# A change to a kernel

A Trainium2 kernel in Tile. Each change is traced through the code before it is run; then its result is given, and at the end why.

## The inputs

From the reference program:

~~~python
D_MODEL = 1024
BATCH = 1
SEQ = 512
DEPTH = 1
N_MIXERS = 2
RMS_EPS = 1e-6
MLA_HEADS = 8
QK_NOPE_DIM = 128
QK_ROPE_DIM = 64
V_HEAD_DIM = 128
Q_LORA_RANK = 384
KV_LORA_RANK = 256
ROPE_THETA = 10000.0
Q_BLOCK = 128
MLA_WIDTH = MLA_HEADS * V_HEAD_DIM
MLA_QK_DIM = QK_NOPE_DIM + QK_ROPE_DIM
MLA_IN_WIDTH = Q_LORA_RANK + KV_LORA_RANK + QK_ROPE_DIM + MLA_WIDTH
HYENA_WIDTH = D_MODEL
HYENA_ORDER = 2
SHORT_CONV = 3
POS_EMB_DIM = 33
POS_BANDS = (POS_EMB_DIM - 1) // 2
FILTER_HIDDEN = 64
N_DIRS = 2
DECAY_TARGET = 1e-2
FAST_DECAY_PCT = 0.3
SLOW_DECAY_PCT = 1.5
MIN_DECAY = math.log(DECAY_TARGET) / SLOW_DECAY_PCT
MAX_DECAY = math.log(DECAY_TARGET) / FAST_DECAY_PCT
FILTER_OUT_GAIN = 0.05
HYENA_IN_WIDTH = (HYENA_ORDER + 1) * HYENA_WIDTH + HYENA_WIDTH
GLA_HEADS = 4
GLA_DK = D_MODEL // 2
GLA_DV = D_MODEL
GLA_GATE_RANK = 16
GLA_TAU = 16.0
GLA_CHUNK = 64
DSA_HEADS = 8
DSA_HEAD_DIM = 128
DSA_LATENT = 256
IDX_HEADS = 8
IDX_DIM = 64
DSA_TOPK = 256
def setup_inputs(seed=0):
    out = dict(first_inputs(seed))
    for name, value in second_inputs(seed + 1).items():
        if name != "x":
            out[name + "_2"] = value
    return out
def setup_inputs(seed=0):
    import zlib
    import numpy as np
    out = dict(_drawn_inputs(seed))
    spreads = {}
    factors = {'l0_norm': 8.0,
     'l0_q_norm': 8.0,
     'l0_kv_norm': 8.0,
     'final_norm': 10.643,
     'gla_w_gate_up_2': 3.104,
     'gla_b_gate_2': 8.0,
     'gla_norm_g_2': 19.182,
     'dsa_kv_norm_g_2': 4.52,
     'norm2_g_2': 8.96}
    for name, (base, spread) in spreads.items():
        noise = np.random.default_rng([zlib.crc32(name.encode()), seed]).standard_normal(out[name].shape)
        drawn = base * np.exp(spread * noise) if base else spread * noise
        out[name] = __import__('jax').numpy.asarray(drawn.astype(out[name].dtype))
    for name, factor in factors.items():
        out[name] = (out[name] * factor).astype(out[name].dtype)
    return out
~~~

## The kernel

This version passes the check below. Parts that the changes do not touch are left out, as marked.

~~~python
import math
from contextlib import ExitStack
import numpy as np
import concourse.bass as bass
import concourse.tile as tile
from concourse import mybir
F32 = mybir.dt.float32
F32R = mybir.dt.float32r
I32 = mybir.dt.int32
U32 = mybir.dt.uint32
AF = mybir.ActivationFunctionType
OP = mybir.AluOpType
AX = mybir.AxisListType
PSUM = bass.MemoryType.PSUM
S = 512
D = 1024
KD = D // 128
EPS = 1e-6
NEG = -3.0e38
MARK = -3.4e38
BIG = -1.0e30
TD = 384
NE = 16384
NA = 29
POOL_U = (3,)
POOL_A = True
LAG = 20
ZB, RT = (0, 1, 7), (1.5, 1.1)
PAIRS = ((0, 1, 16), (1, 1, 8), (2, 1, 5), (3, 1, 4), (4, 1, 3), (5, 3, 2), (8, 8, 1))
VEC = {}
# ... lines 31 to 35 left out
NVEC = _n
class Build:
    def __init__(self, tc, ins, out, dbg=None, upto=9):
        self.tc, self.nc, self.i, self.out = tc, tc.nc, ins, out
        self.dbg = dbg or {}
        self.upto = upto
        self.late, self.after = [], []
    def t(self, pool, shape, tag, dt=F32, bufs=None, name=None):
        kw = {} if bufs is None else {"bufs": bufs}
        return pool.tile(list(shape), dt, name=name or tag, tag=tag, **kw)
    def bank(self, name="bank"):
        return self.ps.tile([128, 512], F32, name=name, tag="bank")
    def s2(self, dt=F32, shape=(128, 512), name="s2"):
        return self.sb.tile(list(shape), dt, name=name, tag="s2", bufs=8)
    def col(self, shape=(128, 1), dt=F32):
        return self.cp.tile(list(shape), dt, name="col", tag="col", bufs=24)
    def two_halves(self, name):
        t = [self.xp.tile([128, 2, 8, 256], F32R, name=f"{name}{n}", tag="X") for n in range(2)]
        return [t[0][:, 0], t[1][:, 0]], [t[0][:, 1], t[1][:, 1]]
    def vec(self, name, j):
        c = VEC[name] + j
        return self.vecs[:, c:c + 1]
    def split(self, hi, lo, src, pool=False):
        nc = self.nc
        nc.scalar.activation(hi, src, AF.Copy)
        e = nc.gpsimd if pool else nc.vector
        e.tensor_tensor(lo, src, hi.bitcast(F32), op=OP.subtract)
    def mm3(self, ps, wh, wl, ah, al, first, last):
        mm = self.nc.tensor.matmul
        mm(ps, wh, ah, start=first, stop=False)
        mm(ps, wh, al, start=False, stop=False)
        mm(ps, wl, ah, start=False, stop=last)
    def wraw(self, ap, shape):
        raw = self.ab.tile([128] + list(shape), F32, name="wr", tag="wr", bufs=2)
        self.nc.sync.dma_start(out=raw, in_=ap)
        return raw
    def wload(self, ap, shape, pool=False, raw=None):
        if raw is None:
            raw = self.wraw(ap, shape)
        hi = self.ab.tile([128] + list(shape), F32R, name="wh", tag="wh", bufs=3)
        lo = self.ab.tile([128] + list(shape), F32R, name="wl", tag="wl", bufs=3)
        self.split(hi, lo, raw, pool)
        return hi, lo
    def rsqrt(self, ps, scale, eps_col):
        nc = self.nc
        w = ps.shape[1]
        sd = self.s2(name="sd")[:, :w]
        nc.scalar.activation(sd, ps, AF.Sqrt, bias=eps_col, scale=scale)
        r = self.s2(name="rstd")[:, :w]
        nc.vector.reciprocal(r, sd)
        return r
    def square_sum(self, n):
        nc, acc, ps, held = self.nc, [], self.bank(), []
        def product(x, hs, start, stop, to=None):
            to = self.late if to is None else to
            to.append(lambda: nc.tensor.matmul(ps[:, hs], self.ones, x, start=start, stop=stop))
        def add(j, sq, hs=slice(0, 512)):
            self.late += held
            held.clear()
# ... lines 95 to 110 left out
    def run_late(self, k):
        if k in (2, 5):
            for _ in range((len(self.late) + 1) // 2 if k == 2 else len(self.late)):
                self.late.pop(0)()
    def proj_halves(self, W, hi, lo, evict):
# ... lines 116 to 118 left out
        for j, hss in steps:
# ... lines 120 to 129 left out
            evict(j, hs, ps[:, hs])
    def proj_units(self, W, c0, n, hi, lo, evict, kt=KD, pool=False, raw=None, halves=0):
        ws = [self.wload(W[c0 + j], [kt, 128], pool) for j in range(halves)]
        pss = [self.bank() for _ in ws]
# ... lines 134 to 153 left out
    def proj(self, *a, **k):
        for _ in self.proj_units(*a, **k):
            pass
    def flush(self):
        late, self.late = self.late, []
        for f in late:
            f()
    def save(self, name, ap):
        if name in self.dbg:
            self.nc.sync.dma_start(out=self.dbg[name], in_=ap)
    def run(self):
        tc, nc = self.tc, self.nc
        with ExitStack() as es:
            self.es = es
            es.enter_context(tc.manual_schedule(engines={mybir.EngineType.PE}))
            pool = lambda name, **k: es.enter_context(tc.tile_pool(name=name, reuse_waits="tile", **k))
# ... lines 170 to 173 left out
            self.sb_pool = tc.tile_pool(name="sb", bufs=1, side="right", reuse_waits="tile")
            self.sb = self.sb_pool.__enter__()
            self.consts()
            with tc.tile_pool(name="pa", bufs=1, reuse_waits="tile") as self.pa:
# ... lines 178 to 180 left out
            with tc.tile_pool(name="pb", bufs=1, reuse_waits="tile") as self.pb:
# ... lines 182 to 184 left out
            with tc.tile_pool(name="pc", bufs=1, reuse_waits="tile") as self.pc:
                self.phase_c(x3)
    def big(self, dt=F32, name="X"):
        return self.xp.tile([128, 8, 512], dt, name=name, tag="X")
    def consts(self):
        nc, i = self.nc, self.i
        c = self.cp
        self.vecs = c.tile([128, NVEC], F32, name="vecs")
        nc.sync.dma_start(out=self.vecs, in_=i["vecs"])
        self.ones = c.tile([128, 128], F32, name="ones")
        nc.vector.memset(self.ones, 1.0)
        self.eps = c.tile([128, 1], F32, name="eps")
        nc.vector.memset(self.eps, EPS)
        self.eps2 = c.tile([128, 1], F32, name="eps2")
        nc.vector.memset(self.eps2, EPS * EPS)
        self.one = c.tile([128, 1], F32, name="one")
        nc.vector.memset(self.one, 1.0)
    def late_consts(self):
        nc, i = self.nc, self.i
        self.ada_start(self.pa, AF.Silu)
        self.ada = [self.cp.tile([128, n], F32, name=f"ada{n}") for n in (16, 32)]
        self.ada_raw = [self.cp.tile([128, n], F32, name=f"ada_raw{n}") for n in (16, 32)]
        self.cos = self.pa.tile([128, 512], F32, name="cos", tag="cos", bufs=1)
        self.sin = self.pa.tile([128, 512], F32, name="sin", tag="sin", bufs=1)
        nc.sync.dma_start(out=self.cos, in_=i["cos"])
        nc.sync.dma_start(out=self.sin, in_=i["sin"])
        self.ident = self.cp.tile([128, 128], F32, name="ident")
        nc.sync.dma_start(out=self.ident, in_=i["ident"])
    def ada_start(self, pool, f):
        nc, i = self.nc, self.i
        crep = pool.tile([128, 1024], F32, name="crep", tag="wa", bufs=2)
        nc.sync.dma_start(out=crep, in_=bass.AP(tensor=i["c"].tensor, offset=i["c"].offset,
                                                ap=[[0, 128], [1, 1024]]))
        self.sc = pool.tile([128, 1024], F32, name="sc", tag="sc", bufs=1)
        nc.scalar.activation(self.sc, crep, f)
        if f == AF.Sigmoid:
            nc.vector.tensor_tensor(self.sc, self.sc, crep, op=OP.mult)
    def ada_cols(self, pool, j0, j1):
        nc, i = self.nc, self.i
        with self.tc.high_priority(offset=-600):
            for j in range(j0, j1):
                w = pool.tile([128, 1024], F32, name="wada", tag="wa", bufs=2)
                nc.sync.dma_start(out=w, in_=i["w_adaT"][j * 128:(j + 1) * 128, :])
                junk = pool.tile([128, 1024], mybir.dt.bfloat16, name="junk", tag="junk", bufs=1)
                nc.vector.scalar_tensor_tensor(junk, w, 1.0, self.sc, op0=OP.mult, op1=OP.mult,
                                               accum_out=self.adac(j, self.ada_raw))
    def adac(self, j, t=None, n=1):
        t = t or self.ada
        return t[0][:, j:j + n] if j < 16 else t[1][:, j - 16:j - 16 + n]
    def ada_end(self, part):
# ... lines 235 to 240 left out
        if part:
            n2 = self.vecs[:, VEC["norm2"]:VEC["norm2"] + 8]
            self.a2 = self.cp.tile([128, 8], F32, name="a2")
            nc.vector.scalar_tensor_tensor(self.a2, self.adac(32, n=8), 1.0, n2, op0=OP.add, op1=OP.mult)
            return
        self.a1 = self.cp.tile([128, 8], F32, name="a1")
# ... lines 247 to 250 left out
    def phase_a(self):
# ... lines 252 to 264 left out
        with self.tc.high_priority(offset=-100):
# ... lines 266 to 272 left out
        raw = self.big(name="craw")
        sums, held = {}, []
        def ev_c(j, ps):
            nonlocal r0
            if j == 0 and r0 is None:
                def first():
                    nonlocal r0
                    for f in late0:
                        f()
                    r0 = self.rsqrt(s0, 1.0 / D, self.eps)
                    self.late_consts()
                    ev_c(0, ps)
# ... lines 285 to 299 left out
        def ev_g(j, ps):
            z = self.s2(name="z")
            nc.vector.tensor_tensor(z, ps, r0, op=OP.mult)
            nc.scalar.activation(sg[:, j], z, AF.Silu)
            self.ada_cols(self.pa, 6 + 2 * j, 8 + 2 * j)
# ... lines 305 to 307 left out
        c2 = self.pa.tile([128, 2, 512], F32R, name="c2", tag="c2")
        ch = [cc[:, j] for j in range(5)]
# ... lines 310 to 314 left out
        kph = self.pa.tile([128, 512], F32R, name="kph", tag="kph", bufs=1)
        kpl = self.pa.tile([128, 512], F32R, name="kpl", tag="kpl", bufs=1)
# ... lines 317 to 321 left out
        def project(pair):
# ... lines 323 to 342 left out
            vh = self.pa.tile([128, 4, 256], F32R, name="vh", tag="v", bufs=4)
            vl = self.pa.tile([128, 4, 256], F32R, name="vl", tag="v", bufs=4)
# ... lines 345 to 368 left out
        def attend():
            turns, sums = [], []
            for hd in range(8):
                qh, ql, kh, kl, vh, vl, qst = st[hd // 2, hd % 2]
                po = self.bank()
                for half in range(2):
                    ph = self.pa.tile([128, 4, 256], F32R, name="ph", tag="pT", bufs=4)
                    pl = self.pa.tile([128, 4, 256], F32R, name="pl", tag="pT", bufs=4)
# ... lines 377 to 399 left out
        def weigh(po, ph, pl, half, hd, vh, vl):
            hs = slice(256 * half, 256 * half + 256)
            for sj in range(4):
                self.mm3(po[:, hs], vh[:, sj], vl[:, sj], ph[:, sj], pl[:, sj], sj == 0, sj == 3)
            og = self.s2(name="og")[:, :256]
            nc.vector.tensor_tensor(og, po[:, hs], sg[:, hd, hs], op=OP.mult)
            self.split(o[0][half][:, hd], o[1][half][:, hd], og)
        def fill():
            for pair in range(1, 4):
                yield from project(pair)
        for _ in project(0):
            pass
        fl = fill()
        for n, _ in enumerate(attend()):
# ... lines 414 to 418 left out
        fe = self.cp.tile([128, 8], F32, name="fe")
# ... lines 420 to 422 left out
        def ev_o(j, hs, ps):
            n = hs.stop - hs.start
            x = x1[:, j, hs]
            for q in range(0, n, 256):
                qs = slice(q, q + 256)
                xr = self.sb.tile([128, 256], F32, name="xr", tag="xr", bufs=2)
# ... lines 429 to 439 left out
        def norm(hs):
            if hs.start == 0:
                self.ada_end(0)
                self.hh, self.hl = self.big(F32R, "hh"), self.big(F32R, "hl")
            self.modulate(x1, self.a1, 0, self.rsqrt(s2[:, hs], 1.0 / D, self.eps2), hs)
        def store(hs):
            rs1 = self.rsqrt(s1[:, hs], 1.0 / D, self.eps)
            for k in range(KD):
                t = self.s2(name="x2")[:, :256]
                nc.vector.scalar_tensor_tensor(t, x1[:, k, hs], self.vec("final_norm", k), rs1,
                                               op0=OP.mult, op1=OP.mult)
                nc.scalar.dma_start(out=self.x2d[:, k, hs], in_=t)
                if "x2" in self.dbg:
                    nc.scalar.dma_start(out=self.dbg["x2"][:, k, hs], in_=t)
# ... lines 454 to 456 left out
    def warm(self, ap):
        self.nc.scalar.activation(self.col(), ap, AF.Sqrt, scale=0.0)
    def modulate(self, x, a, s, r, hs):
        nc = self.nc
        def part(k0):
            for k in range(k0, min(k0 + 3, KD)):
                tmp = self.s2(name="tmp")[:, :256]
                nc.vector.scalar_tensor_tensor(tmp, x[:, k, hs], a[:, k:k + 1], r, op0=OP.mult, op1=OP.mult)
                sh = self.adac(s + k)
                nc.scalar.activation(self.hh[:, k, hs], tmp, AF.Identity, bias=sh)
                nc.vector.scalar_tensor_tensor(self.hl[:, k, hs], tmp, sh, self.hh[:, k, hs].bitcast(F32),
                                               op0=OP.add, op1=OP.subtract)
            if k0 + 3 < KD:
                self.late.append(lambda: part(k0 + 3))
        part(0)
    def rope(self, src, kph, kpl):
        nc = self.nc
        a, b = self.s2(name="ra"), self.s2(name="rb")
        nc.vector.tensor_tensor(a[:64], src[:64], self.cos[:64], op=OP.mult)
        nc.vector.tensor_tensor(b[:64], src[64:], self.sin[64:], op=OP.mult)
        nc.vector.tensor_tensor(a[:64], a[:64], b[:64], op=OP.add)
        for s in (slice(0, 64), slice(64, 128)):
            nc.scalar.activation(kph[s], a[:64], AF.Copy)
        nc.vector.tensor_tensor(kpl[:64], a[:64], kph[:64].bitcast(F32), op=OP.subtract)
        nc.scalar.activation(kpl[64:], kpl[:64].bitcast(F32), AF.Copy)
    def qk(self, name):
        return self.pa.tile([128, 512], F32R, name=name, tag="qk", bufs=16)
# ... lines 484 to 496 left out
    def turn(self, p, w, ph, pl, u):
        tr = self.bank()
        n = w // 128
        for sj in range(n):
            self.nc.tensor.transpose(tr[:, 128 * sj:128 * sj + 128], p[:, 128 * sj:128 * sj + 128], self.ident)
        us = slice(128 * u, 128 * u + 128)
        self.split(ph[:, :n, us], pl[:, :n, us], tr.rearrange("p (s t) -> p s t", t=128)[:, :n])
    def phase_b(self):
        nc, i, tc = self.nc, self.i, self.tc
        hh, hl = self.hh, self.hl
        W = i["w_b"]
        pb = self.pb
        Y = lambda name, dt=F32: pb.tile([128, 8, 512], dt, name=name, tag="Y", bufs=2)
        ckv = pb.tile([128, 4, 512], F32R, name="ckv")
        ch, cl = [ckv[:, 0], ckv[:, 1]], [ckv[:, 2], ckv[:, 3]]
        sel = [pb.tile([128, 256], F32, name="sel0")] + [
            pb.tile([128, 128 * (t + 1)], F32, name=f"sel{t}") for t in range(1, 4)]
        dist = pb.tile([128, 896], F32, name="dist")
# ... lines 515 to 519 left out
        with tc.tile_pool(name="pg", bufs=1, reuse_waits="tile") as pg:
            g2 = lambda name, dt=F32: pg.tile([128, 512], dt, name=name, tag="g2", bufs=15)
            sp = g2("sp")
            iwT = pg.tile([128, 4, 8], F32, name="iwT")
# ... lines 524 to 526 left out
            m64 = pg.tile([128, 128], U32, name="m64")
            nc.sync.dma_start(out=m64, in_=i["m64"])
            la = []
            at = [pg.tile([128, 512], F32, name=f"at{n}") for n in range(1)]
# ... lines 531 to 548 left out
            def iw_turn():
                tr = self.bank()
                for tt in range(4):
                    nc.tensor.transpose(tr[:, 64 * tt:64 * tt + 64], sp[:64, 128 * tt:128 * tt + 128],
                                        self.ident[:64, :64])
                nc.scalar.activation(iwT, tr[:, :256].rearrange("p (t c) -> p t c", c=64)[:, :, 32:40], AF.Copy,
                                     scale=8.0 ** -0.5)
# ... lines 556 to 577 left out
            for n in (64, 128):
                f = self.s2(name="rsf")
                nc.sync.dma_start(out=f, in_=i[f"rs{n}"])
                rs.append(pg.tile([128, 512], mybir.dt.bfloat16, name=f"rs{n}"))
# ... lines 582 to 596 left out
            def ev_qk(j, ps):
                t = g2("gqk")
                nc.scalar.activation(t, ps, AF.Copy, scale=(128 ** -0.5 if j % 2 == 0 else 1.0))
                qk[j] = t
            def gqk(h):
                def ev(j, ps):
                    ev_qk(2 * h + j, ps)
                yield from self.proj_units(W, 8 + 2 * h, 2, hh, hl, ev)
# ... lines 605 to 626 left out
            def ev_r(j, ps):
                t = self.s2(name="silu")
                nc.scalar.activation(t, ps, AF.Silu)
                silu[j] = t
            def fill():
                for h in range(4):
                    if h < 3:
                        yield from gqk(h + 1)
                    def ev(j, ps, h=h):
                        ev_r(2 * h + j, ps)
                    yield from self.proj_units(W, 16 + 2 * h, 2, hh, hl, ev)
# ... lines 638 to 640 left out
            def decays(h):
                q, k = qk[2 * h], qk[2 * h + 1]
                T = 1.0 / 16
# ... lines 644 to 651 left out
                dec = pg.tile([128, 4], F32, name="dec", tag="dec", bufs=2)
# ... lines 653 to 660 left out
            def gla(h):
# ... lines 662 to 683 left out
                S_ = [pg.tile([128, 256], F32, name="S_", tag="S_", bufs=3) for _ in range(3)]
# ... lines 685 to 732 left out
        for tt in (1, 2, 3):
            w = 128 * (tt + 1)
            s = sel[tt]
            cm = self.sb.tile([128, 128], F32, name="cm", tag="xr", bufs=2)
            nc.sync.dma_start(out=cm, in_=i["cm"])
            nc.vector.tensor_tensor(s[:, w - 128:], s[:, w - 128:], cm, op=OP.add)
            for _ in range(16):
                m8 = self.cp.tile([128, 8], F32, name="m8", tag="m8", bufs=4)
# ... lines 741 to 746 left out
        def ev_b(j, ps):
            nc.scalar.activation(sgb[:, j], ps, AF.Copy)
        with tc.tile_pool(name="pz", bufs=1, reuse_waits="tile") as pz:
# ... lines 750 to 752 left out
                def ev_z(_, ps):
                    nc.scalar.activation(sg, ps, AF.Sigmoid)
                def ev_a(_, ps):
                    nc.vector.tensor_tensor(t1[:, j], ps, sg, op=OP.mult)
# ... lines 757 to 762 left out
        with tc.tile_pool(name="pd", bufs=1, reuse_waits="tile") as pd:
            st = {}
            qkt = lambda name: pd.tile([128, 512], F32R, name=name, tag="qk", bufs=7)
            def project(pair):
                wh, wl = self.wload(i["w_uk"][pair], [2, 512], True)
                vh = pd.tile([128, 4, 256], F32R, name="vh", tag="v", bufs=4)
                vl = pd.tile([128, 4, 256], F32R, name="vl", tag="v", bufs=4)
# ... lines 770 to 785 left out
                    def ev_q(_, ps):
                        qh, ql = qkt("qh"), qkt("ql")
                        self.split(qh, ql, ps)
                        st[pair, a] += [qh, ql]
                    yield from self.proj_units(W, 40 + 2 * pair + a, 1, hh, hl, ev_q)
            def attend():
                turns, sums = [], []
                for hd in range(8):
# ... lines 794 to 797 left out
                    for half in range(2):
                        ns = 2 * half + 2
                        ph = pd.tile([128, ns, 256], F32R, name="ph", tag=f"pT{half}", bufs=2)
                        pl = pd.tile([128, ns, 256], F32R, name="pl", tag=f"pT{half}", bufs=2)
# ... lines 802 to 832 left out
            def weigh(po, ph, pl, half, hd, vh, vl):
                hs = slice(256 * half, 256 * half + 256)
                n = 2 * half + 2
                for sj in range(n):
                    self.mm3(po[:, hs], vh[:, sj], vl[:, sj], ph[:, sj], pl[:, sj], sj == 0, sj == n - 1)
                if half:
                    self.split(odh[:, hd], odl[:, hd], po)
            def fill():
                for pair in range(4):
                    yield from project(pair)
                    if pair:
                        c = sum(ZB[:pair - 1])
                        yield from self.proj_units(W, 32 + c, ZB[pair - 1], hh, hl, lambda j, ps, c=c: ev_b(c + j, ps))
# ... lines 846 to 854 left out
        def ev_y(j, ps):
            y = self.s2(name="y")
            nc.vector.tensor_tensor(y, ps, sgb[:, j], op=OP.mult)
            nc.vector.tensor_tensor(y, y, t1[:, j], op=OP.add)
            for hf in range(2):
                self.split(yy[0][hf][:, j], yy[1][hf][:, j], y[:, 256 * hf:256 * hf + 256])
        self.proj(i["w_bb"], 0, 8, odh, odl, ev_y)
        x3 = self.big(name="x3")
        ss, add = self.square_sum(8)
        def ev_3(j, hs, ps):
            n = hs.stop - hs.start
            x = x3[:, j, hs]
            for q in range(0, n, 256):
                qs = slice(q, q + 256)
                xr = self.sb.tile([128, 256], F32, name="xr", tag="xr", bufs=2)
# ... lines 870 to 879 left out
        def norm(hs):
            if hs.start == 0:
                self.hh, self.hl = self.big(F32R, "h2h"), self.big(F32R, "h2l")
            self.modulate(x3, self.a2, 24, self.rsqrt(ss[:, hs], 1.0 / D, self.eps), hs)
# ... lines 884 to 886 left out
    def phase_c(self, x3):
        nc, i, tc, pc = self.nc, self.i, self.tc, self.pc
        hh, hl = self.hh, self.hl
        NT = TD // 128
        gd = tc.dram_tile([TD // 32, 128, 128, 32], F32, name="gates_d")
        x3d = tc.dram_tile([4, 128, 1024], F32, name="x3_d")
        sub = pc.tile([128, 2, 128], F32, name="sub")
        nc.sync.dma_start(out=sub, in_=i["subT"])
        iota = pc.tile([128, 128], F32, name="iota")
        nc.sync.dma_start(out=iota, in_=i["iota"])
        idr = pc.tile([128, 128], F32R, name="idr")
        nc.scalar.activation(idr, self.ident, AF.Copy)
        vals = pc.tile([128, 4, 2, 8, 16], F32, name="vals")
        idxs = pc.tile([128, 4, 2, 8, 16], U32, name="idxs")
        coef = pc.tile([128, 128], F32, name="coef")
        sidx = pc.tile([128, 2, 128], I32, name="sidx")
        at = {}
        def a_units(j):
            wh, wl = au.pop(j, None) or self.wload(i["u"][j], [8, 128], early)
            ps = self.bank()
            for k in range(8):
                self.mm3(ps[:, :TD], wh[:, k], wl[:, k], hh[:, k, :TD], hl[:, k, :TD], k == 0, k == 7)
                if k == 2 and early:
                    au[j + 1] = self.wload(i["u"][j + 1], [8, 128], True)
                yield
            a = pc.tile([128, TD], F32, name="a", tag="a", bufs=NA + 1)
            nc.scalar.activation(a, ps[:, :TD], AF.Gelu)
            at[j] = a
        with tc.tile_pool(name="p1", bufs=1, reuse_waits="tile") as p1:
            def key_scores(q, h, side, S_):
                ps = self.bank()
                for tt in range(4):
                    nc.tensor.matmul(ps[:, 128 * tt:128 * tt + 128], q[:, 128 * tt:128 * tt + 128], sub[:, side],
                                     start=True, stop=True)
                nc.scalar.activation(S_[:, :, side], ps.rearrange("p (t n) -> p t n", n=128), AF.Copy)
                for tt in range(4):
                    self.top16(S_[:, tt, side], vals[:, tt, side, h], idxs[:, tt, side, h])
            S_ = {}
            def ev_q(j, ps):
                h = j // 2
                if j % 2 == 0:
                    S_[h] = p1.tile([128, 4, 2, 128], F32, name="S_", tag="S_", bufs=3)
                q = self.s2(name="q")
                nc.scalar.activation(q, ps, AF.Copy)
                self.late.append(lambda: key_scores(q, h, j % 2, S_[h]))
            self.proj(i["w_q"], 0, 16, hh, hl, ev_q, pool=True, halves=3)
            x3t = [None] * 4
            for tt in range(4):
                t = p1.tile([128, 1024], F32, name="x3t", tag="S_", bufs=3)
# ... lines 936 to 944 left out
        pr = self.es.enter_context(tc.tile_pool(name="pr", bufs=1, side="right", reuse_waits="tile"))
        more = pr.tile([128, 4, 1024], F32, name="rows")
        early, au = True, {0: self.wload(i["u"][0], [8, 128], True)}
        def ahead():
            for j in range(NE // 128):
                yield from a_units(j)
        al = ahead()
        self.pulled = 0
        def pull(n):
            for _ in range(n):
                next(al, None)
                self.pulled += 1
        with tc.tile_pool(name="p2", bufs=1, reuse_waits="tile") as p2:
            self.p2 = p2
            ia, ib, gt = self.choose(0, NT, vals, idxs)
            pull(8 * 19)
            Ts = []
            for tt in range(NT):
                ps = self.bank()
                for n, t in enumerate((ia, ib, gt)):
                    nc.tensor.transpose(ps[:, 128 * n:128 * n + 128], t[:, tt], self.ident)
                T = p2.tile([128, 3, 128], F32, name="T", tag="T", bufs=3)
                nc.scalar.activation(T, ps[:, :384].rearrange("p (n t) -> p n t", t=128), AF.Copy)
                Ts.append(T)
            def one_hots(g):
                T, t0 = Ts[g // 32], 4 * (g % 32)
                o1 = p2.tile([128, 4, 128], F32, name="o1", tag="o1", bufs=3)
                o2 = p2.tile([128, 4, 128], F32, name="o2", tag="o2", bufs=3)
                nc.vector.tensor_tensor(o1, iota[:, None, :].to_broadcast([128, 4, 128]),
                                        T[:, 0, t0:t0 + 4].unsqueeze(2).to_broadcast([128, 4, 128]),
                                        op=OP.is_equal)
                for u in range(4):
                    e = nc.gpsimd if u in POOL_U else nc.vector
                    e.tensor_scalar(o2[:, u], iota, T[:, 1, t0 + u:t0 + u + 1], T[:, 2, t0 + u:t0 + u + 1],
                                    op0=OP.is_equal, op1=OP.mult)
                return o1, o2
            oh = {0: one_hots(0)}
            for c in range(TD // 32):
                gb = self.xp.tile([128, 128, 32], F32, name="gb", tag="X")
                for g in range(8 * c, 8 * c + 8):
                    if g + 1 < TD // 4:
                        oh[g + 1] = one_hots(g + 1)
                    o1, o2 = oh.pop(g)
                    ps = self.bank()
                    for u in range(4):
                        nc.tensor.matmul(ps[:, 128 * u:128 * u + 128], o1[:, u], o2[:, u], start=True, stop=True)
                    pull(1)
                    gs = 4 * (g % 8)
                    nc.scalar.activation(gb[:, :, gs:gs + 4].rearrange("p j t -> p t j"),
                                         ps.rearrange("p (t j) -> p t j", j=128), AF.Copy)
                nc.scalar.dma_start(out=gd[c], in_=gb)
            spx = self.xp.tile([128, 4, 1024], F32, name="spx", tag="X")
            h2t, ysp, rep, fg = [spx[:, n] for n in range(4)]
            n = TD // 32 - 1
            G = {0: spx[:, 2:].rearrange("p n d -> p (n d)")[:, :4 * TD].rearrange("p (c t) -> p c t", t=128)}
            nc.sync.dma_start(out=G[0][:, :n], in_=gd[:n, :, :4].rearrange("c p j t -> p c (j t)"))
            nc.scalar.activation(G[0][:, n], gb[:, :4].rearrange("p j t -> p (j t)"), AF.Copy)
            ia, ib, gt = self.choose(3, 1, vals, idxs)
            for n, (x, y) in enumerate(((ia, ib), (ib, ia))):
                nc.vector.scalar_tensor_tensor(sidx[:, n], x[:, 0], 128.0, y[:, 0], op0=OP.mult, op1=OP.add)
            nc.vector.tensor_copy(coef, gt[:, 0])
            pull(8 * 2)
        rows = self.xp.tile([128, 4, 1024], F32, name="rows", tag="X")
        slots = [more[:, n] for n in range(4)] + [rows[:, n] for n in range(4)]
        for hf in range(2):
            ps = self.bank()
            for k in range(4):
                for n, part in enumerate((hh, hl)):
                    nc.tensor.matmul(ps[:, 128 * k:128 * k + 128], part[:, 4 * hf + k, TD:], idr,
                                     start=(n == 0), stop=(n == 1))
            nc.scalar.activation(h2t[:, 512 * hf:512 * hf + 512], ps, AF.Copy)
        with tc.tile_pool(name="p3", bufs=1, reuse_waits="tile") as p3:
            Y = [self.bank() for _ in range(2 * NT)]
            asp = p3.tile([128, 128], F32, name="asp")
            def gather(e):
                table = i["u_rows"] if e < 128 else i["v"].rearrange("j p d -> (j p) d")
                r = slots[e % 8]
                ix = sidx[:, e // 128, e % 128:e % 128 + 1]
                nc.gpsimd.indirect_dma_start(out=r, out_offset=None, in_=table,
                                             in_offset=bass.IndirectOffsetOnAxis(ap=ix, axis=0))
                return e, r
            def sparse(e, r):
                if e < 128:
                    junk = p3.tile([128, 1024], mybir.dt.bfloat16, name="junk", tag="junk", bufs=1)
                    nc.vector.scalar_tensor_tensor(junk, r, 1.0, h2t, op0=OP.mult, op1=OP.mult,
                                                   accum_out=asp[:, e:e + 1])
                    if e == 127:
                        nc.scalar.activation(asp, asp, AF.Gelu)
                        nc.vector.tensor_tensor(coef, coef, asp, op=OP.mult)
                    return
                e -= 128
                if e == 0:
                    nc.vector.tensor_scalar(ysp, r, coef[:, 0:1], None, op0=OP.mult)
                else:
                    nc.vector.scalar_tensor_tensor(ysp, r, coef[:, e:e + 1], ysp, op0=OP.mult, op1=OP.add)
            ws = {}
            def weights(j):
                if j % 4 == 1 and j + 3 < NJ:
                    g = G[j // 4 + 1] = p3.tile([128, TD // 32, 128], F32, name="G", tag="G", bufs=2)
                    nc.sync.dma_start(out=g, in_=gd[:, :, j + 3:j + 7].rearrange("c p j t -> p c (j t)"))
                w = p3.tile([128, TD], F32, name="w", tag="w", bufs=2)
                c = lambda t: t.rearrange("p (c t) -> p c t", t=32)
                nc.vector.tensor_tensor(c(w), c(at.pop(j)), G[j // 4][:, :, 32 * (j % 4):32 * (j % 4) + 32],
                                        op=OP.mult)
                wh = p3.tile([128, TD], F32R, name="wwh", tag="wwh", bufs=2)
                wl = p3.tile([128, TD], F32R, name="wwl", tag="wwl", bufs=2)
                self.split(wh, wl, w)
                raw = p3.tile([128, 1024], F32, name="vr", tag="vr", bufs=2)
                nc.sync.dma_start(out=raw, in_=i["v"][j])
                vh, vl = self.wload(None, [1024], raw=raw)
                ws[j] = wh, wl, vh, vl
            def finish(tt):
                t, xt = rows[:, tt], xts[:, tt]
                if tt == 3:
                    nc.vector.tensor_tensor(t, ysp, rep, op=OP.mult)
                else:
                    for n in range(2):
                        ns = slice(512 * n, 512 * n + 512)
                        nc.vector.tensor_tensor(t[:, ns], Y[2 * tt + n], rep[:, ns], op=OP.mult)
                nc.vector.tensor_tensor(t, t, xt, op=OP.add)
                ss, sd, r = self.col(), self.col(), self.col()
                nc.scalar.activation(xt, t, AF.Square, accum_out=ss)
                nc.scalar.activation(sd, ss, AF.Sqrt, bias=self.eps, scale=1.0 / D)
                nc.vector.reciprocal(r, sd)
                nc.vector.scalar_tensor_tensor(t, t, r, fg, op0=OP.mult, op1=OP.mult)
                nc.sync.dma_start(out=self.out[128 * tt:128 * tt + 128], in_=t)
            early = False
            NJ = NE // 128
            es, got, ready = 0, [], NJ - self.pulled // 8
            last = ready + LAG
            share = [2 if j < ready else 1 for j in range(last)]
            def used(j):
                return 256 * sum(share[:j]) // sum(share)
            pool_order = tc.manual_schedule(engines={mybir.EngineType.Pool, mybir.EngineType.DVE})
            pool_order.__enter__()
            for j in range(NJ):
                if j == 0:
                    weights(0)
                    while es < 8:
                        got.append(gather(es))
                        es += 1
                pull(8)
                if j + 1 < NJ:
                    weights(j + 1)
                if j == NJ - 2:
                    continue
                for tt in range(NT):
                    ts_ = slice(128 * tt, 128 * tt + 128)
                    for jj in ((j,) if j < NJ - 2 else (j - 1, j)):
                        wh, wl, vh, vl = ws[jj]
                        for n in range(2):
# ... lines 1096 to 1098 left out
                            nc.tensor.matmul(y, wh[:, ts_], vl[:, ns], start=False, stop=False)
                            nc.tensor.matmul(y, wl[:, ts_], vh[:, ns], start=False, stop=(jj == NJ - 1))
                ws.pop(j)
                while got and got[0][0] < used(j):
                    sparse(*got.pop(0))
                while es < 256 and len(got) < 8:
                    got.append(gather(es))
                    es += 1
                if j == last:
                    xts = self.xp.tile([128, 4, 1024], F32, name="xts", tag="X")
                    f = i["final_g"]
                    nc.sync.dma_start(out=fg, in_=bass.AP(tensor=f.tensor, offset=f.offset, ap=[[0, 128], [1, 1024]]))
                if 0 <= (j - last) // 2 < 4 and (j - last) % 2 == 0:
                    tt = 3 - (j - last) // 2
                    nc.sync.dma_start(out=xts[:, tt], in_=x3d[tt])
                if j == last + 2:
                    assert es == 256 and not got
                    for hf in range(2):
                        ps = self.bank()
                        for k in range(4):
                            dg = p3.tile([128, 128], F32, name="dg", tag="dg", bufs=2)
                            c = 40 + 4 * hf + k
                            nc.vector.tensor_scalar(dg, self.ident, self.adac(c), None, op0=OP.mult)
                            nc.tensor.matmul(ps[:, 128 * k:128 * k + 128], self.ones, dg, start=True, stop=True)
                        nc.scalar.activation(rep[:, 512 * hf:512 * hf + 512], ps, AF.Copy)
                if j == last + 4:
                    finish(3)
            for tt in range(NT):
                finish(tt)
            pool_order.__exit__(None, None, None)
    def top16(self, s, v, ix):
        nc = self.nc
        for n in range(2):
            m = v[:, 8 * n:8 * n + 8]
            nc.vector.max(m, s)
            nc.vector.max_index(ix[:, 8 * n:8 * n + 8], m, s)
            if n == 0:
                nc.vector.match_replace(s, m, s, MARK)
    def choose(self, t0, n, vals, idxs):
        nc = self.nc
        def lt(shape, name, dt=F32, tag=None):
            return self.p2.tile([128, n] + list(shape), dt, name=name, tag=tag or name, bufs=1)
        flat = lambda t: t.rearrange("p n h k -> p (n h) k")
        m = 8 * n
        v1, v2 = [vals[:, t0:t0 + n, s] for s in (0, 1)]
        k1, k2 = lt([8, 16], "k1"), lt([8, 16], "k2")
        nc.vector.tensor_copy(k1, idxs[:, t0:t0 + n, 0])
        nc.vector.tensor_copy(k2, idxs[:, t0:t0 + n, 1])
        cand = lt([8, 50], "cand")
        best, ci = lt([8, 16], "best"), lt([8, 16], "ci", U32)
        for t in range(n):
            o = 0
            for a0, k, w in PAIRS:
                out = cand[:, t, :, o:o + k * w].rearrange("p h (a b) -> p h a b", b=w)
                nc.vector.tensor_tensor(out, v1[:, t, :, a0:a0 + k].unsqueeze(3).to_broadcast([128, 8, k, w]),
                                        v2[:, t, :, :w].unsqueeze(2).to_broadcast([128, 8, k, w]), op=OP.add)
                o += k * w
            for h in range(8):
                self.top16(cand[:, t, h], best[:, t, h], ci[:, t, h])
        best, cf, k1, k2, ci = [flat(t) for t in (best, lt([8, 16], "cf"), k1, k2, ci)]
        full = [128, m, 16]
        gt = flat(lt([8, 16], "gt"))
        nc.vector.tensor_tensor(gt, best, best[:, :, 0:1].to_broadcast(full), op=OP.subtract)
        nc.scalar.activation(gt, gt, AF.Exp)
        nc.vector.tensor_copy(cf, ci)
        starts, o = [], 0
        for a0, k, w in PAIRS:
            for _ in range(k):
                starts.append(o)
                o += w
        step = flat(lt([8, 16], "step"))
        nc.vector.tensor_tensor(step[:, :, 1:], k1[:, :, 1:], k1[:, :, :15], op=OP.subtract)
        for a in range(1, 16):
            nc.vector.tensor_scalar(step[:, :, a], step[:, :, a], 64.0, float(starts[a] - starts[a - 1]),
                                    op0=OP.mult, op1=OP.add)
        x, y = flat(lt([8, 16], "x")), flat(lt([8, 16], "y", tag="best"))
        nc.vector.scalar_tensor_tensor(x, k1[:, :, 0:1].to_broadcast(full), 64.0, cf, op0=OP.mult, op1=OP.subtract)
        for a in range(1, 16):
            nc.vector.scalar_tensor_tensor(y, cf, float(starts[a]), step[:, :, a:a + 1].to_broadcast(full),
                                           op0=OP.is_ge, op1=OP.mult)
            nc.vector.tensor_tensor(x, x, y, op=OP.add)
        ki = flat(lt([8, 16], "ki", I32, tag="ci"))
        nc.vector.tensor_scalar(ki, x, 1.0 / 64, None, op0=OP.mult)
        ia = flat(lt([8, 16], "ia", tag="k1"))
        nc.vector.tensor_copy(ia, ki)
        b = cf
        nc.vector.scalar_tensor_tensor(b, ia, 64.0, x, op0=OP.mult, op1=OP.subtract)
        ib = flat(lt([8, 16], "ib", tag="x"))
        nc.vector.tensor_copy(ib, k2[:, :, 0:1].to_broadcast(full))
        nc.vector.tensor_tensor(step[:, :, 1:], k2[:, :, 1:], k2[:, :, :15], op=OP.subtract)
        for a in range(1, 16):
            nc.vector.scalar_tensor_tensor(y, b, float(a), step[:, :, a:a + 1].to_broadcast(full),
                                           op0=OP.is_ge, op1=OP.mult)
            nc.vector.tensor_tensor(ib, ib, y, op=OP.add)
        sm = lt([8], "sm").rearrange("p n h -> p (n h)")
        nc.vector.tensor_reduce(sm, gt, axis=AX.X, op=OP.add)
        nc.vector.reciprocal(sm, sm)
        nc.vector.tensor_tensor(gt, gt, sm.unsqueeze(2).to_broadcast(full), op=OP.mult)
        f = lambda t: t.rearrange("p (n h) k -> p n (h k)", h=8)
        return f(ia), f(ib), f(gt)
def consts_host():
    inv = (1.0 / (10000.0 ** (np.arange(0, 64, 2, dtype=np.float32) / np.float32(64)))).astype(np.float32)
    ang = np.arange(S, dtype=np.float32)[:, None] * inv[None, :]
    cos, sin = np.cos(ang).T.astype(np.float32), np.sin(ang).T.astype(np.float32)
    c = np.concatenate([cos, cos, cos, cos], 0)
    s = np.concatenate([-sin, sin, -sin, sin], 0)
    p, u = np.arange(128)[:, None], np.arange(128)[None, :]
    r = {"cos": c, "sin": s, "ident": np.eye(128, dtype=np.float32)}
    r["dist"] = (p - np.arange(896)[None, :] + 384).astype(np.float32)
    r["sel0"] = np.where(np.arange(256)[None, :] <= p, 0.0, BIG).astype(np.float32)
    r["cm"] = np.where(u <= p, 0.0, NEG).astype(np.float32)
    for n in (64, 128):
        r[f"rs{n}"] = np.ascontiguousarray(np.broadcast_to((np.arange(S) % n != 0).astype(np.float32), (128, S)))
    r["m64"] = ((p <= u) & (p // 64 == u // 64)).astype(np.uint32)
    return r
def _cols(v):
    v = np.asarray(v).reshape(-1, 128)
    return v.T
def _chunks(w, cw=128):
    k, n = w.shape
    return np.ascontiguousarray(w.reshape(k // 128, 128, n // cw, cw).transpose(2, 1, 0, 3))
def layout(g):
    A = np.asarray
# ... lines 1222 to 1264 left out
def kernel(**inputs):
    import concourse.bacc as _bacc
    from concourse.bass_utils import run_bass_kernel_spmd as _run
    arrays = {f"in_{n}": np.ascontiguousarray(a) for n, a in layout(inputs).items()}
    nc = _bacc.Bacc("TRN2", target_bir_lowering=False, num_devices=1)
    ins = {n[3:]: nc.dram_tensor(n, a.shape, mybir.dt.from_np(a.dtype), kind="ExternalInput").ap()
           for n, a in arrays.items()}
    out = nc.dram_tensor("out_0", (S, D), F32, kind="ExternalOutput").ap()
    with tile.TileContext(nc) as tc:
        Build(tc, ins, out).run()
    r = _run(nc, [arrays], core_ids=[0])
    return r.results[0]["out_0"].reshape(1, S, D)
~~~

## The check

Each version is built for the chip and then run in the instruction-level simulator with its race detector on. The run must end, and the outputs must be finite and agree with the reference within bounds. A version can fail by a data race, a semaphore race, a deadlock, NaN or inf, wrong values, a read of memory that it has not written, or a refusal by the build. The simulator fills memory that was never written with NaN and refuses most reads of bytes that still belong to an earlier tile. Tile gives a tile its slot at its first write; tiles of one tag take their slots in the order in which the code first writes them, while other ready work may be reordered; a deadlock over slots is found when the kernel is built.

## Change 1, to the kernel above

~~~diff
--- before.py
+++ after.py
@@ -21,7 +21,7 @@
 BIG = -1.0e30
 TD = 384
 NE = 16384
-NA = 29
+NA = 28
 POOL_U = (3,)
 POOL_A = True
 LAG = 20
@@ -955,8 +955,7 @@
                 next(al, None)
                 self.pulled += 1
         with tc.tile_pool(name="p2", bufs=1, reuse_waits="tile") as p2:
-            self.p2 = p2
-            ia, ib, gt = self.choose(0, NT, vals, idxs)
+            ia, ib, gt = self.choose(0, NT, vals, idxs, p2)
             pull(8 * 19)
             Ts = []
             for tt in range(NT):
@@ -999,10 +998,6 @@
             G = {0: spx[:, 2:].rearrange("p n d -> p (n d)")[:, :4 * TD].rearrange("p (c t) -> p c t", t=128)}
             nc.sync.dma_start(out=G[0][:, :n], in_=gd[:n, :, :4].rearrange("c p j t -> p c (j t)"))
             nc.scalar.activation(G[0][:, n], gb[:, :4].rearrange("p j t -> p (j t)"), AF.Copy)
-            ia, ib, gt = self.choose(3, 1, vals, idxs)
-            for n, (x, y) in enumerate(((ia, ib), (ib, ia))):
-                nc.vector.scalar_tensor_tensor(sidx[:, n], x[:, 0], 128.0, y[:, 0], op0=OP.mult, op1=OP.add)
-            nc.vector.tensor_copy(coef, gt[:, 0])
             pull(8 * 2)
         rows = self.xp.tile([128, 4, 1024], F32, name="rows", tag="X")
         slots = [more[:, n] for n in range(4)] + [rows[:, n] for n in range(4)]
@@ -1049,8 +1044,11 @@
                 wh = p3.tile([128, TD], F32R, name="wwh", tag="wwh", bufs=2)
                 wl = p3.tile([128, TD], F32R, name="wwl", tag="wwl", bufs=2)
                 self.split(wh, wl, w)
-                raw = p3.tile([128, 1024], F32, name="vr", tag="vr", bufs=2)
-                nc.sync.dma_start(out=raw, in_=i["v"][j])
+                if j > ready and j % 2:
+                    raw = self.wraw(i["v"][j], [1024])
+                else:
+                    raw = p3.tile([128, 1024], F32, name="vr", tag="vr", bufs=2)
+                    nc.sync.dma_start(out=raw, in_=i["v"][j])
                 vh, vl = self.wload(None, [1024], raw=raw)
                 ws[j] = wh, wl, vh, vl
             def finish(tt):
@@ -1068,21 +1066,26 @@
                 nc.vector.reciprocal(r, sd)
                 nc.vector.scalar_tensor_tensor(t, t, r, fg, op0=OP.mult, op1=OP.mult)
                 nc.sync.dma_start(out=self.out[128 * tt:128 * tt + 128], in_=t)
+            def choosing():
+                for r in self.choose_units(3, 1, vals, idxs, p3):
+                    yield
+                ia, ib, gt = r
+                for n, (x, y) in enumerate(((ia, ib), (ib, ia))):
+                    nc.vector.scalar_tensor_tensor(sidx[:, n], x[:, 0], 128.0, y[:, 0], op0=OP.mult, op1=OP.add)
+                nc.vector.tensor_copy(coef, gt[:, 0])
             early = False
             NJ = NE // 128
             es, got, ready = 0, [], NJ - self.pulled // 8
             last = ready + LAG
-            share = [2 if j < ready else 1 for j in range(last)]
+            ch, first = choosing(), None
             def used(j):
-                return 256 * sum(share[:j]) // sum(share)
+                share = [3 if k < ready else 1 for k in range(first, last)]
+                return 256 * sum(share[:j - first]) // sum(share)
             pool_order = tc.manual_schedule(engines={mybir.EngineType.Pool, mybir.EngineType.DVE})
             pool_order.__enter__()
             for j in range(NJ):
                 if j == 0:
                     weights(0)
-                    while es < 8:
-                        got.append(gather(es))
-                        es += 1
                 pull(8)
                 if j + 1 < NJ:
                     weights(j + 1)
@@ -1099,11 +1102,15 @@
                             nc.tensor.matmul(y, wh[:, ts_], vl[:, ns], start=False, stop=False)
                             nc.tensor.matmul(y, wl[:, ts_], vh[:, ns], start=False, stop=(jj == NJ - 1))
                 ws.pop(j)
-                while got and got[0][0] < used(j):
-                    sparse(*got.pop(0))
-                while es < 256 and len(got) < 8:
-                    got.append(gather(es))
-                    es += 1
+                for _ in range(2):
+                    if first is None and next(ch, 0) == 0:
+                        first = j
+                if first is not None:
+                    while got and got[0][0] < used(j):
+                        sparse(*got.pop(0))
+                    while es < 256 and len(got) < 8:
+                        got.append(gather(es))
+                        es += 1
                 if j == last:
                     xts = self.xp.tile([128, 4, 1024], F32, name="xts", tag="X")
                     f = i["final_g"]
@@ -1116,7 +1123,7 @@
                     for hf in range(2):
                         ps = self.bank()
                         for k in range(4):
-                            dg = p3.tile([128, 128], F32, name="dg", tag="dg", bufs=2)
+                            dg = p3.tile([128, 128], F32, name="dg", tag="dg", bufs=1)
                             c = 40 + 4 * hf + k
                             nc.vector.tensor_scalar(dg, self.ident, self.adac(c), None, op0=OP.mult)
                             nc.tensor.matmul(ps[:, 128 * k:128 * k + 128], self.ones, dg, start=True, stop=True)
@@ -1134,10 +1141,14 @@
             nc.vector.max_index(ix[:, 8 * n:8 * n + 8], m, s)
             if n == 0:
                 nc.vector.match_replace(s, m, s, MARK)
-    def choose(self, t0, n, vals, idxs):
+    def choose(self, *a):
+        for r in self.choose_units(*a):
+            pass
+        return r
+    def choose_units(self, t0, n, vals, idxs, pool):
         nc = self.nc
         def lt(shape, name, dt=F32, tag=None):
-            return self.p2.tile([128, n] + list(shape), dt, name=name, tag=tag or name, bufs=1)
+            return pool.tile([128, n] + list(shape), dt, name=name, tag=tag or name, bufs=1)
         flat = lambda t: t.rearrange("p n h k -> p (n h) k")
         m = 8 * n
         v1, v2 = [vals[:, t0:t0 + n, s] for s in (0, 1)]
@@ -1153,13 +1164,17 @@
                 nc.vector.tensor_tensor(out, v1[:, t, :, a0:a0 + k].unsqueeze(3).to_broadcast([128, 8, k, w]),
                                         v2[:, t, :, :w].unsqueeze(2).to_broadcast([128, 8, k, w]), op=OP.add)
                 o += k * w
+            yield
             for h in range(8):
                 self.top16(cand[:, t, h], best[:, t, h], ci[:, t, h])
+                if h % 2:
+                    yield
         best, cf, k1, k2, ci = [flat(t) for t in (best, lt([8, 16], "cf"), k1, k2, ci)]
         full = [128, m, 16]
         gt = flat(lt([8, 16], "gt"))
         nc.vector.tensor_tensor(gt, best, best[:, :, 0:1].to_broadcast(full), op=OP.subtract)
         nc.scalar.activation(gt, gt, AF.Exp)
+        yield
         nc.vector.tensor_copy(cf, ci)
         starts, o = [], 0
         for a0, k, w in PAIRS:
@@ -1171,12 +1186,16 @@
         for a in range(1, 16):
             nc.vector.tensor_scalar(step[:, :, a], step[:, :, a], 64.0, float(starts[a] - starts[a - 1]),
                                     op0=OP.mult, op1=OP.add)
+            if a % 8 == 7:
+                yield
         x, y = flat(lt([8, 16], "x")), flat(lt([8, 16], "y", tag="best"))
         nc.vector.scalar_tensor_tensor(x, k1[:, :, 0:1].to_broadcast(full), 64.0, cf, op0=OP.mult, op1=OP.subtract)
         for a in range(1, 16):
             nc.vector.scalar_tensor_tensor(y, cf, float(starts[a]), step[:, :, a:a + 1].to_broadcast(full),
                                            op0=OP.is_ge, op1=OP.mult)
             nc.vector.tensor_tensor(x, x, y, op=OP.add)
+            if a % 5 == 0:
+                yield
         ki = flat(lt([8, 16], "ki", I32, tag="ci"))
         nc.vector.tensor_scalar(ki, x, 1.0 / 64, None, op0=OP.mult)
         ia = flat(lt([8, 16], "ia", tag="k1"))
@@ -1190,12 +1209,14 @@
             nc.vector.scalar_tensor_tensor(y, b, float(a), step[:, :, a:a + 1].to_broadcast(full),
                                            op0=OP.is_ge, op1=OP.mult)
             nc.vector.tensor_tensor(ib, ib, y, op=OP.add)
+            if a % 5 == 0:
+                yield
         sm = lt([8], "sm").rearrange("p n h -> p (n h)")
         nc.vector.tensor_reduce(sm, gt, axis=AX.X, op=OP.add)
         nc.vector.reciprocal(sm, sm)
         nc.vector.tensor_tensor(gt, gt, sm.unsqueeze(2).to_broadcast(full), op=OP.mult)
         f = lambda t: t.rearrange("p (n h) k -> p n (h k)", h=8)
-        return f(ia), f(ib), f(gt)
+        yield f(ia), f(ib), f(gt)
 def consts_host():
     inv = (1.0 / (10000.0 ** (np.arange(0, 64, 2, dtype=np.float32) / np.float32(64)))).astype(np.float32)
     ang = np.arange(S, dtype=np.float32)[:, None] * inv[None, :]
~~~

### Trace

1. The diff, hunk by hunk.
- `NA` 29 to 28: tag `a` in `pc` has `bufs=NA + 1`, so 30 slots become 29, each 384*4 = 1536 bytes.
- `choose(0, NT, ...)` takes `p2` as an argument.
- `choose(3, 1, ...)` and the writes of `sidx` and `coef` leave `p2`.
- `weights`: for odd `j > ready` the raw row block uses tag `wr` (2 slots) in place of `vr`.
- `choosing()` allocates the tiles of `choose_units` in `p3` and writes `sidx` and `coef` there.
- `used`, `share` and the gathers now start at `first`.
- `dg` goes from 2 slots to 1.
- `choose_units` yields between groups of DVE work, and its last yield carries the result.

2. The generator. Is `r` the final triple when `choosing` unpacks it? Earlier yields give None and the last yield gives the triple. The `for` ends only after that, so `ia, ib, gt = r` has the triple. `next(ch, 0)` returns None at a bare `yield` and 0 only at exhaustion, so `first` is set after `sidx` and `coef` are written. Gathers come later and read a written `sidx`.

3. Count of units. How many a-units run before `p3`? The nexts are 8*19 = 152, then 96 (`TD // 32` = 12 turns of 8), then 16: 264 in all. Unit `j` writes its `a` on next 8(j+1)+1. Units 0..31 have their Gelu traced, and unit 32 has its matmuls but no Gelu. `ready` = 128 - 33 = 95. The loop's `pull(8)` at trip `j` traces Gelu of unit 32+j, then the matmuls of unit 33+j.

4. Slots of `a`. When is a slot freed? Only `weights(j)` reads `at.pop(j)`, in the DVE multiply into `w`. With 29 slots, `a` of unit 29 needs w(0), 30 needs w(1), 31 needs w(2), 32 needs w(3), 33 needs w(4). With 30 slots, unit 32 needed only w(2). A Gelu that waits keeps its `ps` bank.

5. Is the p2 phase already stuck at unit 29? Its Gelu is traced at next 241, during g = 88, and w(0) needs `G[0]`, hence g = 95. PE goes on: unit 29 keeps one bank, unit 30 takes another, and the one-hot banks are evicted by other ACT work, which may be reordered since only PE, and later Pool and DVE, are under `manual_schedule`. This closes: `G[0]` does not depend on unit 29.

6. Banks in the loop. PSUM has 8 banks of 2 KiB per partition, as the Trainium skill states in its PSUM notes, and each `bank()` is [128, 512] F32, one whole bank. The pool's own count is in a part left out, but it cannot exceed 8. `Y` holds 2*NT = 6 from its first write in trip 0 until `finish`. Two remain for the units.

7. Trip 0. PE order is unit 33, then Y(0). Unit 33's operands were prefetched at k == 2 of unit 32, while `early` was True. `Y` is not yet written, so unit 33 finds a bank. Tags `wh` and `wl` have 3 slots: unit 33, v(0), v(1). Unit 33's matmuls finish and give a slot to unit 34, whose `wload` is traced in trip 1 before `weights(2)`. DVE passes unit 34's lo and then w(2), so unit 31 is evicted. Y(0) then fits: 6 for `Y`, with units 32 and 33 on the other two. Trip 0 closes.

8. Trip 1. PE order is unit 34's matmuls, then Y(1). Unit 34 needs a bank. The holders are 6 `Y`, unit 32 and unit 33. Gelu of unit 33 needs w(4), and Gelu of unit 32 needs w(3). So does DVE reach w(3) before unit 34 runs?
 - Inside `pool_order` DVE follows the code. After `weights(2)` comes trip 1's choosing work, then trip 2's `pull(8)`, then `weights(3)`.
 - In that `pull(8)`, unit 35 does `self.wload(i["u"][j], [8, 128], early)`. `early` is now False, so its lo subtract is on `nc.vector`, ahead of w(3).
 - v(2) took the slot that Y(0) freed. The 3 slots of `wh`, and likewise of `wl`, are held by unit 34 (its matmuls have not run), v(1) (read by Y(1), behind unit 34 on PE) and v(2) (read by Y(2)).
 - Unit 35's hi and lo therefore have no slot until unit 34 or Y(1) runs.

9. The cycle: unit 34 on PE waits for a bank; the bank waits for Gelu of unit 32; that waits for a slot of `a`, hence w(3); w(3) stands on DVE behind unit 35's lo; that waits for a slot held by unit 34. Can reordering break it? PE and DVE are both fixed by `manual_schedule`, and ACT's next member is blocked on a slot whatever its order. First writes of `a` go in code order, so unit 33 cannot overtake unit 32.

10. The same count against `bufs` of 30: Gelu of unit 32 needs w(2), which DVE passes in trip 1 before unit 35's lo. Unit 34 then gets its bank, and the chain runs on with no slot to spare. The single slot taken away is the one that mattered.

11. Other places. The new `p3` tiles with n = 1: eight tags of 512 bytes, `cand` 8*50*4 = 1600 and `sm` 32, about 5.7 KB per partition. `a` gives back 1536 and `dg` 512. The total of the other pools cannot be formed from the printed lines. `wraw` on tag `wr` is used only for `j > ready` = 95; units end at 127, pulled by trip 95, so at odd j from 97 no unit's raw block competes. `dg` with one slot only orders each DVE write behind the previous matmul.

12. The choosing work in `p3`. Does any of it wait on PE? It uses DVE, plus one Exp on ACT, and reads `vals` and `idxs`, written long before. It adds no way out of the cycle and none into it.

13. Weighing. The gather start, the generator and `sidx` hold. A shortage of space stays possible but uncounted. The cycle at trip 1 follows on every schedule from 29 slots, at most 8 banks and 3 weight slots. The forecast is a deadlock over slots, found when the kernel is built.

Verdict before the run: it deadlocks (chance of passing: 10 in 100).

### Result

The version deadlocked.

~~~text
DeadlockException: Deadlock detected!
Tile G_12939 (needed by I-12940, InstDMACopy from kernel.py::1039) is waiting for a slot of tag 'G' (without tag= or offset=, a tile's tag is its name) of pool 'p3' (bufs=2); all of that tag's slots are held by G_12253, G_12583.
Tile a_12226 (needed by I-12227, InstActivation from kernel.py::913) is waiting for a slot of tag 'a' (without tag= or offset=, a tile's tag is its name) of pool 'pc' (bufs=29); all of that tag's slots are held by a_10029, a_10062, a_10095, a_10128, a_10161, a_10194, a_10227, a_10260, a_10293, a_10326, a_10359, a_10392, a_10463, a_10602, a_10741, a_10880, a_11019, a_11158, a_11297, a_11436, a_11575, a_11714, a_11853, a_11992, a_12114, a_12147, a_9930, a_9963, a_9996.
Tile wr_12552 (needed by I-12553, InstDMACopy from kernel.py::70) is waiting for a slot of tag 'wr' (without tag= or offset=, a tile's tag is its name) of pool 'ab' (bufs=2); all of that tag's slots are held by wr_12394, wr_12471.
Tile bank_12317 (needed by I-12318, InstMatmult from kernel.py::65) is waiting for a slot of tag 'bank' (without tag= or offset=, a tile's tag is its name) of pool 'ps' (bufs=8); all of that tag's slots are held by bank_12149, bank_12205, bank_12206, bank_12207, bank_12208, bank_12209, bank_12210, bank_12228.
Tile wh_12396 (needed by I-12398, InstActivation from kernel.py::60) is waiting for a slot of tag 'wh' (without tag= or offset=, a tile's tag is its name) of pool 'ab' (bufs=3); all of that tag's slots are held by wh_12263, wh_12313, wh_12350.
Tile vr_12591 (needed by I-12592, InstDMACopy from kernel.py::1051) is waiting for a slot of tag 'vr' (without tag= or offset=, a tile's tag is its name) of pool 'p3' (bufs=2); all of that tag's slots are held by vr_12431, vr_12508.
If the tiles on a line above must be live at the same time, raise bufs= for their tag or give some of them another tag.
  line 1294, in kernel: with tile.TileContext(nc) as tc:
~~~

## Trying a fix

Step 9 found this cycle. a_12226 is unit 32's output, bank_12317 unit 34's bank behind eight held ones, and wh_12396 unit 35's operand behind three. `NA = 28` set it off while 33 units still run ahead. Starting one unit fewer before `p3` restores the distance and keeps the smaller tag.

~~~diff
--- before.py
+++ after.py
@@ -999,5 +999,5 @@
             nc.sync.dma_start(out=G[0][:, :n], in_=gd[:n, :, :4].rearrange("c p j t -> p c (j t)"))
             nc.scalar.activation(G[0][:, n], gb[:, :4].rearrange("p j t -> p (j t)"), AF.Copy)
-            pull(8 * 2)
+            pull(8)
         rows = self.xp.tile([128, 4, 1024], F32, name="rows", tag="X")
         slots = [more[:, n] for n in range(4)] + [rows[:, n] for n in range(4)]
~~~

The nexts before `p3` become 256, so trip j traces Gelu of unit 31+j and the matmuls of unit 32+j. With 29 slots, unit 31 needs w(2), the passing kernel's distance, and DVE reaches w(2) before unit 34's operands. `ready` becomes 96 and `last` 116; unit 127 still exists before w(127), and the gathers end by 116. The space of `p3` remains uncounted, and a later fault may have been hidden, but the slot counts favour a pass. Chance of passing: 83 in 100.

The patched version passed the check.

The run confirms the forecast: with 256 pulls before `p3` the build finds no cycle, and the check passes; the patched version was not run on a chip. The patch cures the fault by removing the wait cycle. It gives up one a-unit traced before `p3`, so `ready` is 96 and `last` 116. The 29 slots and the spread choosing work stay. No hunk was tested alone.

## Why change 1 failed

The rule comes from the code and the message: the Gelu that must free a bank may need only a `w` which DVE passes before the operands that wait for that bank's next user. In the passing kernel 30 slots kept that distance, with unit 32 waiting only for w(2). `pull(8)` restores it with 29 slots, because each trip's Gelu is one unit earlier.

On a chip. The build stops while the instructions are being ordered, so no program exists and nothing reaches a chip.

The trace in hindsight. The forecast of a deadlock was right. Steps 8 and 9 decided it, and both hold. Recounted, the 264 pulls of step 3, next 241 at g = 88 in step 5 and the sizes in step 11 hold as well.

Step 6 left the bank pool's size to left-out lines; the message prints `bufs=8`. Step 5's doubt is settled, because the 29 holders of `a` can only be units 3 to 31 when unit 32 waits, so unit 29 did get its slot. Step 11's open space total is settled by the patched version, which keeps the same tiles and passes. Step 10's 30 slots together with the rest of the change were not run.

To carry over. When a change takes a slot from a tile produced ahead of its consumer, recount for the first loop trips which consumer frees the next slot, and whether that consumer stands, on an engine whose order is fixed, behind work that waits on the producer. Where the slots have none to spare, as here, taking one away needs a producer that runs one unit less ahead, or another way to break the cycle.
